# A change to a kernel

A Trainium2 kernel in raw Bass. Each change is traced through the code before it is run; then its result is given, and at the end why.

## The inputs

From the reference program:

~~~python
D_MODEL = 1024
BATCH = 1
SEQ = 512
DEPTH = 2
HEAD_DIM = 64
MIX_WIDTH = D_MODEL
ATT_Q_HEADS = (MIX_WIDTH // 2) // HEAD_DIM
ATT_KV_HEADS = 2
ATT_GROUP = ATT_Q_HEADS // ATT_KV_HEADS
ATT_WIDTH = ATT_Q_HEADS * HEAD_DIM
ATT_KV_WIDTH = ATT_KV_HEADS * HEAD_DIM
WINDOW = 128
BLOCK = 128
RWKV_HEADS = (MIX_WIDTH // 4) // HEAD_DIM
RWKV_WIDTH = RWKV_HEADS * HEAD_DIM
DECAY_LORA = 64
ICLR_LORA = 64
GATE_LORA = 128
RWKV_GN_EPS = 64e-5
CONV_WIDTH = MIX_WIDTH - ATT_WIDTH - RWKV_WIDTH
CONV_K = 3
ATT_PROJ_WIDTH = ATT_WIDTH + 2 * ATT_KV_WIDTH
RWKV_SIZES = (RWKV_WIDTH, RWKV_WIDTH, RWKV_WIDTH, DECAY_LORA, ICLR_LORA, GATE_LORA)
RWKV_PROJ_WIDTH = 3 * RWKV_WIDTH + DECAY_LORA + ICLR_LORA + GATE_LORA
CONV_PROJ_WIDTH = 3 * CONV_WIDTH
PROJ_WIDTH = ATT_PROJ_WIDTH + RWKV_PROJ_WIDTH + CONV_PROJ_WIDTH
D_FF = 2816
N_MOD = 9
EPS = 1e-6
DEPTH_2 = 1
DSA_PATTERNS = ((128, 1), (512, 4), (2048, 16))
DSA_GROUPS = 3
DSA_HEADS = 8
DSA_HEAD_DIM = 64
DSA_BLOCK = 128
def setup_inputs(seed=0):
    out = dict(first_inputs(seed))
    for name, value in second_inputs(seed + 1).items():
        if name != "x":
            out[name + "_2"] = value
    return out
def setup_inputs(seed=0):
    import zlib
    import numpy as np
    out = dict(_drawn_inputs(seed))
    spreads = {}
    factors = {'att_q_gain': 6.126,
     'att_k_gain': 6.606,
     'att_sinks': 3.67,
     'rwkv_w_w2': 8.0,
     'rwkv_a0': 3.192,
     'rwkv_a_w2': 3.246,
     'rwkv_gn_w': 3.021,
     'rwkv_gn_b': 8.0,
     'gdn_norm_w_2': 6.229,
     'w_up_a_2': 2.825}
    for name, (base, spread) in spreads.items():
        noise = np.random.default_rng([zlib.crc32(name.encode()), seed]).standard_normal(out[name].shape)
        drawn = base * np.exp(spread * noise) if base else spread * noise
        out[name] = jnp.asarray(drawn.astype(out[name].dtype))
    for name, factor in factors.items():
        out[name] = (out[name] * factor).astype(out[name].dtype)
    return out
~~~

## The kernel

This version passes the check below. Parts that the changes do not touch are left out, as marked.

~~~python
import math
from contextlib import ExitStack
import concourse.bass as bass
from concourse import mybir
F32 = mybir.dt.float32
F32R = mybir.dt.float32r
ALU = mybir.AluOpType
ACT = mybir.ActivationFunctionType
AX = mybir.AxisListType
P = 128
T = 512
D = 1024
# ... lines 13 to 45 left out
        self.group, self.chunk, self.out, self.phase = group, chunk, out, phase
# ... lines 47 to 62 left out
        self.eng, self.sem, self.n = eng, sem, 0
# ... lines 64 to 69 left out
HD = 64
NB = T // P
PAIRS = 4
# ... lines 73 to 75 left out
LEVELS = 5
S1, S2, O_BANK, E_BANK, LEVEL_BANK = 0, 1, 2, 3, 4
# ... lines 78 to 83 left out
LAYERS = DEPTH
# ... lines 85 to 88 left out
DILATION = (1, 4, 16)
VEC2 = {"norm": 8, "final": 8, "conv": 48, "gdn_norm": 1, "a_log": 1, "dt": 1}
VEC2_AT = {k: sum(list(VEC2.values())[:i]) for i, k in enumerate(VEC2)}
NVEC2 = sum(VEC2.values())
POOL_MIX = 12
MIX_ORDER = (4, 5, 0, 1, 2, 3, 6, 7, 8, 9, 10, 11, 12, 13, 14, 15, 16, 17, 18, 19)
ATT_SLOT = 7
GATES_BESIDE = 2
# ... lines 97 to 104 stand in the diff
        for f in (2 * l, 2 * l + 1):
            if f % 2:
# ... lines 107 to 121 left out
    with ExitStack() as ctx:
        def sb(name, shape, dt=F32):
            return ctx.enter_context(nc.sbuf_tensor(name, shape, dt))
        def sem(name):
            return ctx.enter_context(nc.semaphore(name))
# ... lines 127 to 158 left out
        def tiles(name, first, count, shape=None, dt=F32):
            used[0] = first * T
            assert first + count <= TT, name
            return place(name, shape or [P, count, T], dt)
# ... lines 163 to 204 left out
        d_bt = nc.alloc_sbuf_tensor_at("d_bt", [P, 2, 4, 2, HD], F32, offset=hn_lo_at + 4 * 4 * T)
        d_u = tiles("d_u", 42, 1, [P, 2, 2, HD])
        ds_q = [tiles(f"ds_q{g}", 4 * g, 4) for g in range(3)]
        ds_kv = [tiles(f"ds_kv{g}", 12 + 8 * g, 8) for g in range(2)]
        ds_v = [tiles(f"ds_v{g}", 16 + 8 * g, 4, [P, PAIRS, NB, P]) for g in range(2)]
        ds_s = tiles("ds_s", 28, 4, [P, 2, 4, 256])
        ds_p = tiles("ds_p", 32, 2)
# ... lines 212 to 228 stand in the diff
        gd_more = tiles("gd_more", 39, 1)
        gd_kt = tiles("gd_kt", 20, 4, [P, PAIRS, NB, P])
        gd_vt = tiles("gd_vt", 35, 4, [P, PAIRS, NB, P])
# ... lines 232 to 253 left out
        gd_decay = sb("gd_decay", [P, PAIRS, 2 * NB])
        gd_cols = sb("gd_cols", [P, 2, NB, 8])
# ... lines 256 to 261 left out
        ident = sb("ident", [P, P])
# ... lines 263 to 266 left out
        restart = sb("restart", [P, T])
# ... lines 268 to 280 left out
        ds_max = nc.alloc_sbuf_tensor_at("ds_max", [P, 3, T], F32, offset=rstd_at)
# ... lines 282 to 287 left out
        ps = ctx.enter_context(nc.psum_tensor("ps", [P, 8, T], F32))
# ... lines 289 to 295 left out
        gdu = Unit(group=LAYERS * NB // 2, chunk=2 * LAYERS * NB, out=LAYERS * NB, phase=LAYERS, per=2, pairs=4, xy=gd_xy, yf=gd_yf,
# ... lines 297 to 355 left out
        delta_ub = sem("delta_ub")
        delta_mc1 = sem("delta_mc1")
        delta_more = sem("delta_more")
        delta_mats = sem("delta_mats")
# ... lines 360 to 375 left out
        gd_e_logs = sem("gd_e_logs")
        gd_e_masked = sem("gd_e_masked")
        gd_exp_log = sem("gd_exp_log")
        gd_log_ready = sem("gd_log_ready")
        gd_log_spread = sem("gd_log_spread")
        gd_log_turned = sem("gd_log_turned")
        gd_normed = sem("gd_normed")
# ... lines 383 to 390 stand in the diff
        gd_tokens_b = sem("gd_tokens_b")
        gd_turned = sem("gd_turned")
# ... lines 393 to 399 left out
        dsa_mixed = sem("dsa_mixed")
# ... lines 401 to 404 left out
        dsa_v_turned = sem("dsa_v_turned")
        dsa_swapped = [sem("dsa_swapped_even"), sem("dsa_swapped_odd")]
# ... lines 407 to 413 stand in the diff
        ya_ready = sem("ya_ready")
        merged = sem("merged")
# ... lines 416 to 455 left out
        def half(c):
            return slice(HD * c, HD * c + HD)
# ... lines 458 to 460 left out
            return ps[:, LEVEL_BANK + 2 * a:LEVEL_BANK + 2 * a + 2].rearrange("p b (j k) -> p (b j) k", k=256)
        def heads4(ap, a):
# ... lines 463 to 469 stand in the diff
                for a in range(2):
                    if m == 0:
                        pool.wait_ge(delta_ub, 2 * G + a + 1)
                    if m >= 2:
# ... lines 474 to 479 stand in the diff
            pool.tensor_tensor(gd_ei[:].rearrange("p q j t -> p (q j) t"), e, masks4(UP, 8), ALU.mult).then_inc(gd_e_masked, 1)
            pool.tensor_tensor(e, e, masks4(PAIR_LOW, 8), ALU.mult).then_inc(gd_e_masked, 1)
        def dsa_tile(group, m):
            return ds_q[group][:, m:m + 1] if m < 4 else ds_kv[group % 2][:, m - 4:m - 3]
# ... lines 484 to 493 left out
        def _(sp):
            sp.dma_start(c_row[:], w["c"].broadcast_to([P, D])).then_inc(c_row_loaded, 16)
# ... lines 496 to 506 left out
            sp.dma_start(sinks[:], w["sinks"].broadcast_to([P, DEPTH, 8])).then_inc(vec_loaded, 16)
            for (kind, at, n, size), p0 in zip(phases, starts):
                if kind == "up" and at == (1, 0):
                    sp.wait_ge(mixed_ready, 1)
                    sp.dma_start(c_row[:], w["c"].broadcast_to([P, D])).then_inc(c_row_loaded, 16)
                def load(i, odd):
# ... lines 513 to 525 left out
                    sp.dma_start(w_raw[:, slot, 0:size], w[kind](at, i)).then_inc(raw_loaded[slot], 16)
# ... lines 527 to 541 left out
        def _(pool):
            def select(out_, pattern, base, cm, op, fill=0.0):
                pool.affine_select(out_, out_, pattern, op, fill, base=base, channel_multiplier=cm).then_inc(mask_step, 1)
                nstep[0] += 1
                pool.wait_ge(mask_step, nstep[0])
            def fill(ap, value):
                pool.memset(ap, value).then_inc(mask_step, 1)
                nstep[0] += 1
                pool.wait_ge(mask_step, nstep[0])
            nstep = [0]
            def make_masks(pool):
# ... lines 553 to 563 left out
                def compact(which, scale=1.0):
                    pool.tensor_tensor(mask[:, which], full[:, 0:HD], full[:, HD:P], ALU.add).then_inc(mask_step, 1)
                    nstep[0] += 1
                    pool.wait_ge(mask_step, nstep[0])
                    if scale != 1.0:
                        pool.tensor_scalar(mask[:, which], mask[:, which], scale, None, ALU.mult).then_inc(mask_step, 1)
# ... lines 570 to 595 left out
                pool.tensor_tensor(mask[:, EYE], ident[:, 0:HD], ident[:, HD:P], ALU.add).then_inc(mask_step, 1)
# ... lines 597 to 604 left out
                def own(ins):
                    n[0] += 1
                    ins.then_inc(mix_pool_own, 1)
                    pool.wait_ge(mix_pool_own, POOL_MIX * l + n[0])
# ... lines 609 to 625 left out
            def second_pool(pool):
# ... lines 627 to 630 left out
                fill(ds_mask[:], 0.0)
                select(ds_mask[:, 0:2 * P], [[-1, 2 * P]], P, 1, ALU.is_ge, NEG)
                select(ds_mask[:, 0:2 * P], [[1, 2 * P]], 0, -1, ALU.is_ge, NEG)
                m = ds_mask[:, 2 * P:3 * P]
                select(m, [[-1, P]], 0, 1, ALU.is_ge, NEG)
# ... lines 636 to 662 stand in the diff
                for n in range(first, last):
# ... lines 664 to 707 left out
        def norm_add(dve, n, j):
# ... lines 709 to 713 left out
            dve.tensor_tensor(rstd[:], sq[:, 0] if j == 1 else rstd[:], sq[:, j % 2], ALU.add).then_inc(sq_added, 1)
# ... lines 715 to 721 left out
        def norm_act(act, n, shift, last=False):
# ... lines 723 to 739 left out
        def norm_dve(dve, own, n, gain, scale, shift, rstd_done=False):
# ... lines 741 to 746 left out
            def low(j):
# ... lines 748 to 750 left out
                else:
                    dve.scalar_tensor_tensor(hn_lo[:, j], tmp[:, j % 2], shift[:, j:j + 1], hn_hi[:, j].bitcast(F32),
                                             ALU.add, ALU.subtract).then_inc(hn_ready, 1)
# ... lines 754 to 783 left out
        def pe_piece(pe, p, slot, K, tiles, x_hi, x_lo, ready, by_k=False, weights=None):
# ... lines 785 to 789 left out
            def products(t, k):
# ... lines 791 to 794 left out
                bank = main[slot][t]
# ... lines 796 to 929 left out
        def att_scores_pe(pe, l, u):
            n, pair, U = u // 2, u % 2, 8 * l + u
# ... lines 932 to 1042 left out
        def narrow_pe(pe, p, ready=None, tiles=2, by_k=False, guests=None):
            slot = p % 2
            pe.wait_ge(w_lo_ready, p + 1)
            def free(t):
                if t == 0:
                    pe.wait_ge(act_evac, p)
                else:
                    pe.wait_ge(dve_evac, p)
            def products(t, k):
                col = (k * tiles + t) * P
                wh, wl = w_hi[:, slot, col:col + P], w_lo[:, slot, col:col + P]
                pe.matmul(ps[:, t], wh, hn_hi[:, k], start=(k == 0), stop=False)
                pe.matmul(ps[:, t], wh, hn_lo[:, k], start=False, stop=False)
                last = pe.matmul(ps[:, t], wl, hn_hi[:, k], start=False, stop=(k == KD - 1))
                if k == KD - 1:
                    last.then_inc(first_done if t < tiles - 1 else piece_done, 1)
            if by_k:
                for t in range(tiles):
                    free(t)
                for k in range(KD):
                    if ready:
                        ready(k)
                    for t in range(tiles):
                        products(t, k)
                for t in range(tiles):
                    guests(t)
            else:
                for t in range(tiles):
                    free(t)
                    for k in range(KD):
                        products(t, k)
                    if guests:
                        guests(t)
# ... lines 1076 to 1079 left out
        def project_pe(pe, kind, at, n, first_wait=None, tiles=2, by_k=False):
# ... lines 1081 to 1095 left out
        def project_act(act, kind, at, n, size, dest, group=None):
# ... lines 1097 to 1103 left out
        def project_dve(dve, kind, at, n, size, dest, group=None):
            p0 = start_of[kind, at]
            def piece(i, odd):
# ... lines 1107 to 1109 left out
                dve.tensor_copy(unshuffle(dest[:, bass.ds(2 * i + 1, 1), :], group), in_order(main[s][1], group)).then_inc(dve_evac, 1)
# ... lines 1111 to 1113 left out
        def dsa_scores_pe(pe, a, u):
            n, pair, U = u // 2, u % 2, A0 + 8 * a + u
# ... lines 1116 to 1132 left out
        def dsa_pv_pe(pe, a, u):
            n, pair, U = u // 2, u % 2, A0 + 8 * a + u
# ... lines 1135 to 1165 left out
        def dsa_masked_dve(dve, own, a, u):
# ... lines 1167 to 1175 left out
            dve.scalar_tensor_tensor(s, scores, HD ** -0.5, m.unsqueeze(1).broadcast_to([P, 4, wide]),
                                     ALU.mult, ALU.add).then_inc(att_masked, 1)
# ... lines 1178 to 1181 left out
        def dsa_rope_dve(dve, own, f, m):
# ... lines 1183 to 1190 left out
            dve.tensor_tensor(x, x, ds_t[:, m % 2], ALU.add).then_inc(dsa_roped, 1)
# ... lines 1192 to 1199 left out
        def dsa_turned_act(act, a, u):
            U = A0 + 8 * a + u
# ... lines 1202 to 1205 left out
        def dsa_out_act(act, a, u):
            n, pair, U = u // 2, u % 2, A0 + 8 * a + u
# ... lines 1208 to 1213 left out
        def first_evac_act(act, p, dest, group=None, func=ACT.Copy):
            act.wait_ge(first_done, narrow_at(p) + 1)
            act.activation(unshuffle(dest, group), in_order(ps[:, 0], group), func).then_inc(act_evac, 1)
        def second_evac_dve(dve, p, dest, group=None):
            dve.wait_ge(piece_done, p + 1)
            dve.tensor_copy(unshuffle(dest, group), in_order(ps[:, 1], group)).then_inc(dve_evac, 1)
        def whole(p):
            return (p, p % 2), size_of(p)
        def square_sums_pe(pe):
            for half_ in range(4):
                pe.wait_ge(gd_squared, half_ + 1)
                for i in range(2):
                    j, first = 2 * (half_ % 2) + i, 64 if half_ < 2 else 32
# ... lines 1227 to 1229 left out
                last.then_inc(gd_sums, 1)
        def gd_columns_pe(pe):
            pe.wait_ge(gd_rows_ready, 1)
            pe.wait_ge(gd_roots, 1)
            sources = ((gd_rows[0:8, 0], 0), (gd_more[32:40, 0], 32), (gd_rows[32:40, 0], 32))
            for which, (row, at) in enumerate(sources):
                for n in range(NB):
                    col = 32 * which + 8 * n
                    last = pe.matmul(ps[:, 2, col:col + 8], row[:, n * P:(n + 1) * P], ident[at:at + 8, at:at + 8], start=True, stop=True)
                if which == 0:
# ... lines 1240 to 1304 stand in the diff
        def merge_gate(pe, p0, i, odd, ks):
            slot = (p0 + odd) % 2
            bank = merge_bank(p0, i, odd, 0)
            for k in ks:
                wh, wl = w_hi[:, slot, k * P:(k + 1) * P], w_lo[:, slot, k * P:(k + 1) * P]
                pe.matmul(bank, wh, hn_hi[:, k], start=(k == 0), stop=False)
                pe.matmul(bank, wh, hn_lo[:, k], start=False, stop=False)
                pe.matmul(bank, wl, hn_hi[:, k], start=False, stop=(k == KD - 1))
        def second_pe(pe):
            nn = 3 * LAYERS * KD
            for f in range(4):
                p0 = start_of["dsa_in", f] if f < 3 else start_of["gdn_in", 0]
                for i in range(6):
                    first = f == 0 and i == 0
                    narrow_pe(pe, p0 + i, (lambda k: pe.wait_ge(hn_ready, nn + k + 1)) if first else None, by_k=first,
                              guests=lambda t: dsa_guests_pe(pe, f, 2 * i + t))
# ... lines 1321 to 1323 left out
            for which in range(2):
                for group in range(3):
                    for n in range(NB):
                        last = pe.matmul(ps[0:8, 2 + 3 * which + group, n * P:(n + 1) * P], ds_stat[:, group, which, n], ident[:],
                                         start=True, stop=True)
            last.then_inc(dsa_stat_turned, 1)
            pz, pg = start_of["dsa_z", 0], start_of["gdn_z", 0]
            narrow_pe(pe, pz)
# ... lines 1332 to 1348 stand in the diff
                pe.wait_ge(w_lo_ready, p + 1)
                pe.wait_ge(act_evac, p - 1)
                pe.wait_ge(dve_evac, p - 1)
                first = p0 == start_of["merge", 0] and isinstance(i, int) and i == 0
                merge_gate(pe, p0, i, odd, range(GATES_BESIDE, KD) if first else range(KD))
                if y_ready:
                    y_ready()
                bank = merge_bank(p0, i, odd, 1)
                for k in range(4):
                    wh, wl = (x[:, slot, (KD + k) * P:(KD + k + 1) * P] for x in (w_hi, w_lo))
                    pe.matmul(bank, wh, y_hi[:, k], start=(k == 0), stop=False)
                    pe.matmul(bank, wh, y_lo[:, k], start=False, stop=False)
                    last = pe.matmul(bank, wl, y_hi[:, k], start=False, stop=(k == 3))
                last.then_inc(piece_done, 1)
            def y_sums():
                pe.wait_ge(delta_o_ready, OUTS)
                pe.wait_ge(delta_state, STATES)
# ... lines 1366 to 1374 stand in the diff
                merge(i, i % 2, start_of["merge", 0], ya_hi, ya_lo, None if i else y_sums)
            steps(pe, KD, lambda i, odd: merge(i, odd, start_of["merge", 1], yb_hi, yb_lo,
# ... lines 1377 to 1385 left out
            for t in range(2):
                for k in range(KD):
                    col = (2 * k + t) * P
                    wh, wl = w_hi[:, slot, col:col + P], w_lo[:, slot, col:col + P]
                    bank = main[slot][t]
# ... lines 1391 to 1400 left out
        def second_act(act):
# ... lines 1402 to 1428 left out
            pz, pg, pm = start_of["dsa_z", 0], start_of["gdn_z", 0], start_of["merge", 0]
# ... lines 1430 to 1432 left out
            act.activation(gd_k[:], gd_k[:], ACT.Silu).then_inc(act_own, 1)
            split_act(act, *whole(pz))
            act.wait_ge(act_own, 1)
            for h in range(2):
                act.activation(gd_kq[:, 0, 2 * h:2 * h + 2], gd_kq[:, 1, 2 * h:2 * h + 2], ACT.Square).then_inc(gd_squared, 1)
# ... lines 1438 to 1441 left out
            act.activation(gd_rows[32:40, 2], ps[32:40, 0], ACT.Relu, bias=v2("dt")[32:40]).then_inc(act_evac, 1)
            act.wait_ge(act_evac, p + 1)
            act.activation(gd_rows[32:40, 1], gd_rows[32:40, 1], ACT.Exp, scale=-1.0).then_inc(act_own, 1)
            act.wait_ge(act_own, 2)
            act.activation(gd_rate[32:40], v2("a_log")[32:40], ACT.Exp)
            act.activation(gd_rows[32:40, 1], gd_rows[32:40, 1], ACT.Ln, bias=ones[32:40, 0:1]).then_inc(gd_softplus, 1)
            act.wait_ge(dsa_shifted, 1)
            act.activation(ds_max[0:8], ds_max[0:8], ACT.Exp).then_inc(dsa_exp_shifted, 1)
            split_act(act, *whole(pz + 1))
            for h in range(2):
                act.wait_ge(gd_sums, h + 1)
                act.activation(gd_kq[:, 0, 2 * h:2 * h + 2], gd_k[:, 2 * h:2 * h + 2], ACT.Square).then_inc(gd_squared, 1)
            first_evac_act(act, pz, ds_z[:, 0:1])
            split_act(act, *whole(pg))
            act.wait_ge(gd_sums, 4)
# ... lines 1457 to 1460 left out
            act.activation(gd_rows[32:40, 1], ps[32:40, 2], ACT.Sqrt, bias=eps[32:40]).then_inc(gd_roots, 1)
# ... lines 1462 to 1465 left out
            act.activation(gd_neglog[:].rearrange("p n h -> p (n h)"), ps[:, 2, 16 * NB:24 * NB], ACT.Copy, scale=-1.0).then_inc(gd_log_ready, 1)
            act.wait_ge(gd_log_ready, 1)
            gd_e_act(act, 0)
            act.wait_ge(gd_conv, 4 * 6)
            act.activation(gd_q[:], gd_v[:], ACT.Silu).then_inc(act_own, 1)
            act.wait_ge(dve_evac, pz + 2)
            act.wait_ge(act_evac, pz + 2)
            act.activation(ds_z[:], ds_z[:], ACT.Silu).then_inc(dsa_z_ready, 1)
            first_evac_act(act, pg, gz(0).rearrange("p (a t) -> p a t", a=1), func=ACT.Silu)
            split_act(act, *whole(pm))
            first_evac_act(act, pg + 1, gz(2).rearrange("p (a t) -> p a t", a=1), func=ACT.Silu)
            act.wait_ge(dve_evac, pg + 2)
            act.activation(gz(1), gz(1), ACT.Silu)
            act.activation(gz(3), gz(3), ACT.Silu).then_inc(act_own, 1)
            act.activation(warm[:], eps[:], ACT.Exp)
            gd_delta_act(act)
# ... lines 1482 to 1487 stand in the diff
                def piece(i, odd):
                    s = (p0 + odd) % 2
                    split_act(act, *ahead(p0, KD, MERGE, i, odd))
                    if part == 0 and i == 0:
                        act.wait_ge(gd_y_sums, 1)
                        act.activation(gd_roots_y[:], ps[:, 4:8], ACT.Sqrt, bias=gd_eps[:], scale=1.0 / HD).then_inc(gd_y_roots, 1)
                    if part == 0 and 2 <= i < 6:
# ... lines 1495 to 1528 left out
        def gd_conv_dve(dve, i):
# ... lines 1530 to 1533 left out
            for back in range(4):
                for t in range(2):
                    c = c0[:, t, back:T]
                    raw = gd_raw[:, 2 * (i % 2) + t, 0:T - back]
# ... lines 1538 to 1540 left out
                    else:
                        last = dve.scalar_tensor_tensor(c, raw, tap, c, ALU.mult, ALU.add)
# ... lines 1543 to 1566 stand in the diff
            norm_dve(dve, own, 3 * LAYERS, v2("norm", 0, 8), None, None)
# ... lines 1568 to 1589 left out
            pz, pg, pm = start_of["dsa_z", 0], start_of["gdn_z", 0], start_of["merge", 0]
# ... lines 1591 to 1619 left out
            own(dve.tensor_tensor(r[:, 3], r[:, 0], r[:, 1], ALU.add))
            own(dve.tensor_tensor(r[:, 3], r[:, 3], r[:, 2], ALU.add))
            own(dve.reciprocal(r[:, 3], r[:, 3]))
# ... lines 1623 to 1655 stand in the diff
            dve.wait_ge(ya_high, 1)
            dve.tensor_tensor(ya_lo[:], ds_q[0][:], ya_hi[:].bitcast(F32), ALU.subtract).then_inc(ya_ready, 1)
            for part in range(2):
                p0 = start_of["merge", part]
                if part:
                    dve.wait_ge(dve_evac, p0)
                def piece(i, odd):
# ... lines 1663 to 1680 left out
                    else:
                        dve.tensor_tensor(mg_g[:, s], mg_g[:, s], main[s][1], ALU.mult).then_inc(mg_step, 1)
                        dve.wait_ge(mg_step, i + 1)
                        dve.tensor_tensor(mj, mj, mg_g[:, s], ALU.add).then_inc(dve_evac, 1)
# ... lines 1685 to 1722 left out
        def mix_pe(pe, l):
            v = l + 1
            p0 = start_of["mix_in", (l, 0)]
            for i in range(MIX_TILES // 2):
                narrow_pe(pe, p0 + i, (lambda k: pe.wait_ge(hn_ready, (3 * l + 1) * KD + k + 1)) if i == 0 else None, by_k=i == 0,
                          guests=lambda t: att_guests_pe(pe, l, 2 * i + t))
# ... lines 1729 to 1739 left out
            def turn(which):
# ... lines 1741 to 1745 left out
                pe.wait_ge(factors_ready, 5 * l + 2 + which)
                src = rw_ed if which else rw_a
# ... lines 1748 to 1763 left out
            def out_products(i, ks, ts=(0, 1)):
                slot = (p1 + i) % 2
                for t in ts:
                    bank = out_bank(p1, i, t)
# ... lines 1768 to 1774 left out
            def beside_chunk(i):
                if i == 0:
                    pe.wait_ge(w_lo_ready, p1 + 1)
                    pe.wait_ge(others_lo, len(OTHERS) * v)
                    pe.wait_ge(delta_xy_ready, 4 * LEVELS * (rwu[l].group + 2))
# ... lines 1780 to 1807 left out
        def mats_pe(pe, d, s, ready=None):
# ... lines 1809 to 1812 left out
            for a in range(2):
# ... lines 1814 to 1816 left out
                def low(hp, j, c):
                    tok = slice(n * P + HD * c, n * P + HD * c + HD)
# ... lines 1819 to 1821 left out
                def up(hp, j, c):
                    tok = slice(n * P + HD * c, n * P + HD * c + HD)
# ... lines 1824 to 1826 left out
                def more(hp, j, c):
                    tok = slice(n * P + HD * c, n * P + HD * c + HD)
# ... lines 1829 to 1852 left out
        def read_more(pe, d, s, a, hp, j, c):
            n, j0 = d.block(s, a)
            tok = slice(n * P + HD * c, n * P + HD * c + HD)
# ... lines 1856 to 1945 left out
        def read_pe(pe, d, s, i):
            n, c = d.place(s, i)
            C = d.chunk + d.per * s + i
            tok = slice(n * P + HD * c, n * P + HD * c + HD)
# ... lines 1950 to 1962 left out
        def solve_pe(pe, d, s, i):
# ... lines 1964 to 1966 left out
            for j in range(d.pairs):
                a, jj = d.head(i, j)
                for hp in range(2):
                    bank, at = d.u_from(hp, j)
# ... lines 1971 to 2014 left out
        def u_act(act, d, s, i):
# ... lines 2016 to 2018 left out
            src = ps[half(c), S2, 256:512] if d.pairs == 2 else ps[half(c), S1:S1 + 2, 256:512]
            dst = d.u[half(c)].rearrange("p h j t -> p (h j t)" if d.pairs == 2 else "p h j t -> p h (j t)")
# ... lines 2021 to 2072 left out
        def rw_delta_act(act, d):
            for m in range(LEVELS):
# ... lines 2075 to 2077 left out
                if m in (1, 2):
                    act.wait_ge(rw_turned, 3 * d.phase + m + 1)
                    dest = rw_bt if m == 1 else rw_kt
                    act.activation(dest[:].rearrange("p a b c -> p a (b c)"), ps[:, 0:2], ACT.Copy).then_inc(rw_tokens_a, 1)
# ... lines 2082 to 2143 left out
        def spread_pe(pe, s):
            if s:
                pe.wait_ge(gd_e_logs, s)
            for q in range(4):
                for j in range(2):
                    for c in range(2):
                        at = (2 * q + j) * HD
                        tok = slice(s * P + HD * c, s * P + HD * c + HD)
# ... lines 2152 to 2154 left out
        def gd_e_act(act, s):
            act.wait_ge(gd_log_spread, s + 1)
            if s:
                act.wait_ge(delta_start, 2 * (gdu.group + s))
# ... lines 2159 to 2163 left out
            last.then_inc(gd_e_logs, 1)
            act.wait_ge(gd_e_logs, s + 1)
            act.activation(gd_e[:], gd_e[:], ACT.Exp, scale=-1.0).then_inc(gd_e_ready, 1)
        def gd_masks_dve(dve, s):
# ... lines 2168 to 2170 left out
            for a in range(2):
# ... lines 2172 to 2175 left out
                dve.tensor_tensor(um, raw[:, :, HD:3 * HD].rearrange("p h (w t) -> p h w t", w=2),
                                  heads4(gd_ei[:], a).unsqueeze(2).broadcast_to([P, 4, 2, HD]), ALU.mult).then_inc(delta_ub, 1)
# ... lines 2178 to 2183 left out
                dve.tensor_tensor(xy, xy, masks4(EYE, 8), ALU.add).then_inc(delta_start, 1)
        def gd_delta_pe(pe):
            d = gdu
            mats_pe(pe, d, 0, lambda a: pe.wait_ge(gd_normed, a + 1))
# ... lines 2188 to 2191 left out
            for it in range(3):
                gd_item_pe(pe, it)
            for m in range(LEVELS):
# ... lines 2195 to 2206 stand in the diff
                solve_pe(pe, d, s, 0)
                level_v_pe(pe, d, s + 1, 0)
# ... lines 2209 to 2216 stand in the diff
                read_pe(pe, d, s, 1)
                level_v_pe(pe, d, s + 1, 2)
# ... lines 2219 to 2227 left out
            pe.wait_ge(gd_e_logs, NB)
# ... lines 2229 to 2252 left out
                out_act(act, d, NB - 1, i)
        def gd_delta_dve(dve, own):
# ... lines 2255 to 2267 stand in the diff
                level_dve(dve, d, s + 1, 1)
                rhs_dve(dve, own, d, s, 1)
# ... lines 2270 to 2276 left out
        def mix_act(act, l):
# ... lines 2278 to 2282 left out
            def exps(u):
                U, pair = 8 * l + u, u % 2
# ... lines 2285 to 2290 left out
                act.activation(att_es[:, pair], att_dd[:, pair], ACT.Exp).then_inc(att_exp, 1)
# ... lines 2292 to 2297 left out
            def out(u):
                n, pair, U = u // 2, u % 2, 8 * l + u
# ... lines 2300 to 2407 left out
        def mix_dve(dve, own, l):
# ... lines 2409 to 2417 left out
            def masked(u):
                U, pair = 8 * l + u, u % 2
# ... lines 2420 to 2535 left out
            def out_piece(i, odd):
# ... lines 2537 to 2547 left out
                for t in range(2):
                    hj = h[:, bass.ds(2 * i + t, 1), :].rearrange("p a t -> p (a t)")
                    src = tmp[:, s] if t == 0 else out_bank(p1, i, 1)
# ... lines 2551 to 2604 left out
    for at, tile in enumerate((2, 4, 3, 5, 0, 1)):
        columns[conv + at * P:conv + (at + 1) * P] = np.arange(conv + tile * P, conv + (tile + 1) * P)
    return np.concatenate([columns[m * P:(m + 1) * P] for m in MIX_ORDER])
def mix_rows():
# ... lines 2609 to 2612 left out
def host_vec(g):
    import numpy as np
    col = lambda v, n: v.reshape(DEPTH, n, P).transpose(2, 0, 1)
    parts = {
# ... lines 2617 to 2703 left out
        def piece(at, i, ap=aps[name]):
# ... lines 2705 to 2710 left out
~~~

## The check

Each version is built for the chip and then run in the instruction-level simulator with its race detector on. The run must end, and the outputs must be finite and agree with the reference within bounds. A version can fail by a data race, a semaphore race, a deadlock, NaN or inf, wrong values, a read of memory that it has not written, or a refusal by the build. The simulator fills memory that was never written with NaN and refuses most reads of bytes that still belong to an earlier tile.

## Change 1, to the kernel above

~~~diff
--- before.py
+++ after.py
@@ -97,8 +97,7 @@
 SUM_COLS = 72
 RECURRENT = (4, 5)
 OTHERS = (0, 1, 2, 3, 6, 7)
-GD_ITEMS = (("values", 0), ("values", 1), ("values", 2), ("values", 3), ("decays", 0), ("keys", 0), ("keys", 1), ("decays", 1),
-            ("keys", 2), ("keys", 3), ("decays", 2), ("decays", 3))
+GD_ITEMS = (("values", 0), ("values", 1), ("values", 2), ("values", 3), ("keys", 0), ("keys", 1), ("keys", 2), ("keys", 3))
 def program(nc, w, out):
     phases = []
     for l in range(LAYERS):
@@ -212,17 +211,17 @@
         ds_table = tiles("ds_table", 34, 2)
         ds_t = tiles("ds_t", 36, 2)
         ds_mask = tiles("ds_mask", 38, 1, [P, 3 * P])
-        sel_mix = tiles("sel_mix", 39, 1, [P, PAIRS, P])
         ds_z = tiles("ds_z", 28, 4)
         ds_sums = tiles("ds_sums", 35, 4)
-        ds_turned = [tiles("ds_turned0", 12, 2), tiles("ds_turned1", 14, 2)]
+        row_spread = [tiles("row_spread0", 35, 4), tiles("row_spread1", 12, 4)]
+        mix_rows = nc.dram_tensor("mix_rows", (8, 3, T), F32, kind="Internal").ap()
+        gd_head_rows = nc.dram_tensor("gd_head_rows", (3, 8, T), F32, kind="Internal").ap()
         gd_raw = tiles("gd_raw", 34, 4)
         gd_conv_out = [tiles(name, at, 4) for name, at in (("gd_q", 20), ("gd_k", 24), ("gd_v", 40))]
         gd_q, gd_k, gd_v = gd_conv_out
         gd_kq = tiles("gd_kq", 12, 8, [P, 2, PAIRS, T])
         gd_rows = tiles("gd_rows", 32, 3, [P, 3, T])
         sel_head = tiles("sel_head", 44, 1, [P, 8, HD])
-        sel_pair = tiles("sel_pair", 45, 1, [P, PAIRS, P])
         gd_kbg = tiles("gd_kbg", 4, 4)
         gd_qd = tiles("gd_qd", 8, 4)
         gd_y = gd_qd
@@ -383,8 +382,8 @@
         gd_roots = sem("gd_roots")
         gd_rows_ready = sem("gd_rows_ready")
         gd_softplus = sem("gd_softplus")
-        gd_spread = sem("gd_spread")
         gd_k_normed = sem("gd_k_normed")
+        gd_decayed = sem("gd_decayed")
         gd_k_rooted = sem("gd_k_rooted")
         gd_squared = sem("gd_squared")
         gd_sums = sem("gd_sums")
@@ -407,7 +406,10 @@
         dsa_shifted = sem("dsa_shifted")
         dsa_stat_turned = sem("dsa_stat_turned")
         dsa_weights = sem("dsa_weights")
-        dsa_weights_spread = sem("dsa_weights_spread")
+        rows_out = sem("rows_out")
+        row_spread_in = [sem(f"row_spread_in{i}") for i in range(2)]
+        gd_decays_in = [sem("gd_decays_in_read"), sem("gd_decays_in_key")]
+        gd_read_ready = sem("gd_read_ready")
         dsa_z_ready = sem("dsa_z_ready")
         ya_f_ready = sem("ya_f_ready")
         ya_high = sem("ya_high")
@@ -463,7 +465,7 @@
             return ap[:, 2 * a:2 * a + 2].rearrange("p q j t -> p (q j) t")
         def masks4(which, n=4):
             return mask[:, which:which + 1].broadcast_to([P, n, HD])
-        def delta_pool(pool, d, s):
+        def delta_pool(pool, d, s, beside=None):
             G = d.group + s
             for m in range(LEVELS):
                 i = LEVELS * G + m
@@ -474,6 +476,46 @@
                         pool.wait_ge(delta_v1_summed, 4 * (i - 2) + 2 * a + 2)
                     pool.tensor_tensor(heads4(d.bt[:, m % 2], a), heads4(d.ub(G % 2), a), masks4(LEVEL + m),
                                        ALU.mult).then_inc(delta_bt_ready, 1)
+                if beside and m < LEVELS - 1:
+                    beside(m)
+        def mix_spread_pool(pool, at, group):
+            rows = mix_rows[:, group].rearrange("(a h j) t -> a h j t", a=2, h=2)
+            for hp in range(2):
+                for a in range(2):
+                    pool.dma_start(row_spread[at][half(hp), 2 * a:2 * a + 2],
+                                   rows[a, hp:hp + 1].broadcast_to([HD, 2, T])).then_inc(row_spread_in[at], 16)
+        def head_spread_pool(pool, dest, which, landed):
+            rows = gd_head_rows[which].rearrange("(j h) t -> h j t", h=2)
+            for hp in range(2):
+                pool.dma_start(dest[half(hp)], rows[hp:hp + 1].broadcast_to([HD, PAIRS, T])).then_inc(landed, 16)
+        def spread_rows_pool(pool):
+            pool.wait_ge(dsa_weights, 1)
+            pool.dma_start(mix_rows[:], ds_max[0:8]).then_inc(rows_out, 16)
+            pool.wait_ge(rows_out, 16)
+            mix_spread_pool(pool, 0, 0)
+            pool.wait_ge(gd_sums, 4)
+            mix_spread_pool(pool, 1, 1)
+            pool.wait_ge(gd_roots, 1)
+            pool.dma_start(gd_head_rows[1], gd_rows[0:8, 0]).then_inc(rows_out, 16)
+            pool.dma_start(gd_head_rows[2], restart[32:40]).then_inc(rows_out, 16)
+            pool.wait_ge(dsa_mixed, 1)
+            mix_spread_pool(pool, 0, 2)
+            pool.wait_ge(gd_k_rooted, 1)
+            pool.dma_start(gd_head_rows[0], gd_rows[32:40, 1]).then_inc(rows_out, 16)
+            pool.wait_ge(rows_out, 64)
+            pool.wait_ge(dsa_mixed, 2)
+            head_spread_pool(pool, row_spread[1], 0, row_spread_in[1])
+            head_spread_pool(pool, gd_kbg, 2, gd_decays_in[1])
+            gd_e_pool(pool, 0)
+            pool.wait_ge(dsa_mixed, 3)
+            head_spread_pool(pool, row_spread[0], 1, row_spread_in[0])
+            head_spread_pool(pool, gd_qd, 2, gd_decays_in[0])
+        def gated_pool(pool):
+            pool.wait_ge(dsa_z_ready, 1)
+            pool.tensor_tensor(ds_q[0][:], ds_q[0][:], ds_z[:], ALU.mult).then_inc(ya_f_ready, 1)
+        def gd_read_pool(pool, j):
+            pool.wait_ge(gd_decays_in[0], 32)
+            pool.tensor_tensor(gd_qd[:, j], gd_kq[:, 1, j], gd_qd[:, j], ALU.mult).then_inc(gd_read_ready, 1)
         def gd_e_pool(pool, s):
             pool.wait_ge(gd_e_ready, s + 1)
             e = gd_e[:].rearrange("p q j t -> p (q j) t")
@@ -636,27 +678,19 @@
                 sub = T // DILATION[2]
                 m = m.rearrange("p (r i) -> p r i", i=sub)
                 select(m, [[sub, P // sub], [0, sub]], sub - 1, -1, ALU.is_ge, NEG)
-                fill(sel_mix[:], 0.0)
-                sm = sel_mix[:].rearrange("p j (h i) -> p j h i", h=2)
-                for pair in range(2):
-                    select(sm[:, 2 * pair:2 * pair + 2], [[-1, 2], [-2, 2], [0, HD]], -4 * pair, 1, ALU.not_equal, 1.0)
                 pool.memset(pool_mark[:], 0.0).then_inc(masks_ready, 1)
                 fill(sel_sum[:], 0.0)
                 fill(sel_sum[0:HD, SUM_COLS:SUM_COLS + 1], 1.0)
                 fill(sel_sum[HD:P, SUM_COLS + 1:SUM_COLS + 2], 1.0)
                 fill(gd_eps[:], EPS * HD * EPS)
                 fill(sel_head[:], 0.0)
-                fill(sel_pair[:], 0.0)
                 for first in (0, 32, 64):
                     select(sel_head[:], [[-1, 8], [0, HD]], -first, 1, ALU.not_equal, 1.0)
-                    if first < 64:
-                        select(sel_pair[:].rearrange("p j (h i) -> p j h i", h=2), [[-2, PAIRS], [-1, 2], [0, HD]], -first, 1,
-                               ALU.not_equal, 1.0)
                 pool.memset(pool_mark[:], 0.0).then_inc(masks_ready, 1)
-                pool.wait_ge(dsa_weights_spread, 6)
-                gd_e_pool(pool, 0)
+                spread_rows_pool(pool)
+                gated_pool(pool)
                 for s in range(NB):
-                    delta_pool(pool, gdu, s)
+                    delta_pool(pool, gdu, s, None if s else lambda m: gd_read_pool(pool, m))
                     if s < NB - 1:
                         gd_e_pool(pool, s + 1)
             def load_ada(first, last):
@@ -1240,65 +1274,29 @@
                     last.then_inc(gd_log_turned, 1)
                     pe.wait_ge(gd_log_turned, 1)
             last.then_inc(gd_log_turned, 1)
-        def gd_key_spreads_pe(pe):
-            pe.wait_ge(gd_k_rooted, 1)
-            pe.wait_ge(gd_log_ready, 1)
-            pe.wait_ge(gd_e_logs, 1)
-            for h in range(2):
-                if h:
-                    pe.wait_ge(dsa_mixed, 5)
-                for i in range(2):
-                    last = pe.matmul(ps[:, 2 + 2 * h + i], sel_pair[32:40, 2 * h + i], gd_rows[32:40, 1], start=True, stop=True)
-                last.then_inc(gd_spread, 1)
-            for h in range(2):
-                if h:
-                    pe.wait_ge(gd_k_normed, 1)
-                else:
-                    pe.wait_ge(dsa_mixed, 6)
-                for i in range(2):
-                    last = pe.matmul(ps[:, (2 if h else 6) + i], sel_pair[0:8, 2 * h + i], gd_rows[0:8, 0], start=True, stop=True)
-                last.then_inc(gd_spread, 1)
         def gd_item_bank(it):
-            return E_BANK if it == len(GD_ITEMS) - 1 else it % 3
+            return it % 3
         def gd_item_pe(pe, it):
             kind, n = GD_ITEMS[it]
             bank = gd_item_bank(it)
-            if it >= 3 and bank != E_BANK:
+            if it >= 3:
                 pe.wait_ge(gd_tokens_b, it - 2)
             for b in range(NB):
                 dst = ps[:, bank, b * P:(b + 1) * P]
-                if kind == "decays":
-                    last = pe.matmul(dst, sel_pair[32:40, b], restart[32:40, n * P:(n + 1) * P], start=True, stop=True)
-                else:
-                    src = gd_q if kind == "values" else gd_k
-                    last = pe.transpose(dst, src[:, n, b * P:(b + 1) * P], ident[:])
+                src = gd_q if kind == "values" else gd_k
+                last = pe.transpose(dst, src[:, n, b * P:(b + 1) * P], ident[:])
             last.then_inc(gd_turned, 1)
         def gd_item_dve(dve, own, it):
             kind, n = GD_ITEMS[it]
             bank = gd_item_bank(it)
             dve.wait_ge(gd_turned, it + 1)
-            if kind == "decays":
-                tok = slice(n * P, (n + 1) * P)
-                src = ps[:, bank].rearrange("p (j t) -> p j t", t=P)
-                own(dve.tensor_copy(gd_decay[:, :, 2 * n:2 * n + 2], src.rearrange("p j (c i) -> p j c i", i=HD)[:, :, :, HD - 1]))
-                dve.tensor_tensor(gd_kbg[:, :, tok], gd_kq[:, 0, :, tok], src, ALU.mult)
-                dve.tensor_tensor(gd_qd[:, :, tok], gd_kq[:, 1, :, tok], src, ALU.mult).then_inc(gd_tokens_b, 1)
-            else:
-                dest, which = (gd_vt, 0) if kind == "values" else (gd_kt, 1)
-                by_head = lambda ap: ap.rearrange("p n (h t) -> p n h t", h=2)
-                dve.tensor_tensor(by_head(dest[:, n]), by_head(ps[:, bank].rearrange("p (n t) -> p n t", t=P)),
-                                  gd_cols[:, which, :, 2 * n:2 * n + 2].unsqueeze(3).broadcast_to([P, NB, 2, HD]),
-                                  ALU.mult).then_inc(gd_tokens_b, 1)
-        def mix_bank(part):
-            return 4 + 2 * (part % 2)
-        def mix_spread_pe(pe, part):
-            group, h = part // 2, part % 2
-            pe.wait_ge(dsa_weights, 1)
-            if part >= 2:
-                pe.wait_ge(dsa_mixed, part - 1)
-            for i in range(2):
-                last = pe.matmul(ps[:, mix_bank(part) + i], sel_mix[0:8, 2 * h + i], ds_max[0:8, group], start=True, stop=True)
-            last.then_inc(dsa_weights_spread, 1)
+            dest, which = (gd_vt, 0) if kind == "values" else (gd_kt, 1)
+            by_head = lambda ap: ap.rearrange("p n (h t) -> p n h t", h=2)
+            dve.tensor_tensor(by_head(dest[:, n]), by_head(ps[:, bank].rearrange("p (n t) -> p n t", t=P)),
+                              gd_cols[:, which, :, 2 * n:2 * n + 2].unsqueeze(3).broadcast_to([P, NB, 2, HD]),
+                              ALU.mult).then_inc(gd_tokens_b, 1)
+        def gd_decayed_dve(dve, j):
+            dve.tensor_tensor(gd_kbg[:, j], gd_kq[:, 0, j], gd_kbg[:, j], ALU.mult).then_inc(gd_decayed, 1)
         def merge_bank(p0, i, odd, t):
             first = p0 == start_of["merge", 0] and isinstance(i, int) and i == 0
             return main[(p0 + odd) % 2][1 - t if first else t]
@@ -1332,17 +1330,11 @@
             pe.wait_ge(dsa_shifted, 1)
             pe.wait_ge(masks_ready, 3)
             square_sums_pe(pe)
-            def spread_parts(parts):
-                for part in parts:
-                    mix_spread_pe(pe, part)
-            def key_factors():
-                spread_parts((5,))
-                gd_key_spreads_pe(pe)
-            narrow_pe(pe, pz + 1, guests=lambda t: None if t else spread_parts((0, 1)))
+            narrow_pe(pe, pz + 1)
             gd_columns_pe(pe)
             spread_pe(pe, 0)
-            narrow_pe(pe, pg, guests=lambda t: spread_parts((4,) if t else (2, 3)))
-            narrow_pe(pe, pg + 1, guests=lambda t: None if t else key_factors())
+            narrow_pe(pe, pg)
+            narrow_pe(pe, pg + 1)
             gd_delta_pe(pe)
             def merge(i, odd, p0, y_hi, y_lo, y_ready=None):
                 p, slot = p0 + i, (p0 + odd) % 2
@@ -1366,9 +1358,8 @@
                 pe.wait_ge(gd_y_squared, 1)
                 for j in range(4):
                     pe.matmul(ps[:, 4 + j], blk[:], gd_kq[:, 0, j], start=True, stop=False, skip_group_check=True)
-                    for hp in range(2):
-                        last = pe.matmul(ps[half(hp), 4 + j], sel_head[64:72, 2 * j + hp], gd_rows[64:72, 0], start=False, stop=True,
-                                         skip_group_check=True)
+                    last = pe.matmul(ps[:, 4 + j], sel_head[64:72, 2 * j:2 * j + 2].rearrange("p h i -> p (h i)"), gd_rows[64:72, 0],
+                                     start=False, stop=True, skip_group_check=True)
                 last.then_inc(gd_y_sums, 1)
                 pe.wait_ge(ya_ready, 1)
             for i in range(KD):
@@ -1482,6 +1473,7 @@
             act.wait_ge(delta_state, STATES)
             act.wait_ge(delta_o_ready, OUTS)
             act.activation(gd_kq[:, 0], gd_y[:], ACT.Square).then_inc(gd_y_squared, 1)
+            act.wait_ge(ya_f_ready, 1)
             act.activation(ya_hi[:], ds_q[0][:], ACT.Copy).then_inc(ya_high, 1)
             for part in range(2):
                 p0 = start_of["merge", part]
@@ -1543,24 +1535,19 @@
                 last.then_inc(gd_conv, 1)
                 if back < 3:
                     dve.wait_ge(gd_conv, 4 * i + back + 1)
-        def mix_dve_part(dve, own, part):
-            group, h = part // 2, part % 2
-            w = ps[:, mix_bank(part):mix_bank(part) + 2]
-            o = ds_q[group][:, 2 * h:2 * h + 2]
-            y = ds_q[0][:, 2 * h:2 * h + 2]
-            dve.wait_ge(dsa_weights_spread, part + 1)
+        def mix_group_dve(dve, own, group):
+            at = 1 if group == 1 else 0
+            w, y, o, d = row_spread[at], ds_q[0], ds_q[group], DILATION[group]
+            dve.wait_ge(row_spread_in[at], 128 if group == 2 else 64)
             if group == 0:
-                dve.tensor_tensor(y, y, w, ALU.mult).then_inc(dsa_mixed, 1)
+                dve.tensor_tensor(y[:], y[:], w[:], ALU.mult).then_inc(dsa_mixed, 1)
                 return
-            d = DILATION[group]
-            t = ds_turned[h]
-            natural = lambda ap: ap.rearrange("p j (i r) -> p j i r", r=d)
-            for j in range(2):
-                last = dve.tensor_tensor(t[:, j].rearrange("p (i r) -> p i r", r=d), o[:, j].rearrange("p (r i) -> p i r", r=d),
-                                         w[:, j].rearrange("p (i r) -> p i r", r=d), ALU.mult)
-            last.then_inc(dsa_mixed, 1)
-            dve.wait_ge(dsa_mixed, part + 1)
-            own(dve.tensor_tensor(y, y, t[:], ALU.add))
+            for j in range(PAIRS):
+                by_token = w[:, j].rearrange("p (i r) -> p i r", r=d)
+                last = dve.tensor_tensor(by_token, o[:, j].rearrange("p (r i) -> p i r", r=d), by_token, ALU.mult)
+            own(last)
+            dve.wait_ge(dsa_mixed, group)
+            dve.tensor_tensor(y[:], y[:], w[:], ALU.add).then_inc(dsa_mixed, 1)
         def second_dve(dve, own):
             dve.wait_ge(vec2_loaded, 16)
             dve.wait_ge(masks_ready, 1)
@@ -1623,33 +1610,27 @@
             dve.tensor_tensor(mx, mx, r[:, 3:4].broadcast_to([8, 3, T]), ALU.mult).then_inc(dsa_weights, 1)
             second_evac_dve(dve, pz, ds_z[:, 1:2])
             split_dve(dve, *whole(pg))
-            mix_dve_part(dve, own, 0)
-            mix_dve_part(dve, own, 1)
             dve.wait_ge(gd_roots, 1)
             dve.reciprocal(g_rows[:, 1], g_rows[:, 1]).then_inc(gd_k_rooted, 1)
+            mix_group_dve(dve, own, 0)
             second_evac_dve(dve, pz + 1, ds_z[:, 3:4])
             split_dve(dve, *whole(pg + 1))
-            mix_dve_part(dve, own, 2)
-            mix_dve_part(dve, own, 3)
+            mix_group_dve(dve, own, 1)
+            mix_group_dve(dve, own, 2)
             second_evac_dve(dve, pg, gz(1).rearrange("p (a t) -> p a t", a=1))
-            mix_dve_part(dve, own, 4)
-            mix_dve_part(dve, own, 5)
+            dve.wait_ge(row_spread_in[1], 96)
+            dve.tensor_tensor(gd_k[:], gd_k[:], row_spread[1][:], ALU.mult).then_inc(gd_k_normed, 1)
+            dve.wait_ge(row_spread_in[0], 160)
+            dve.wait_ge(gd_k_normed, 1)
             for b in range(2):
-                k = gd_k[:, 2 * b:2 * b + 2]
-                dve.wait_ge(gd_spread, b + 1)
-                dve.tensor_tensor(k, k, ps[:, 2 + 2 * b:4 + 2 * b], ALU.mult).then_inc(gd_k_normed, 1)
-            for b in range(2):
-                at = 2 if b else 6
-                dve.wait_ge(gd_spread, b + 3)
-                dve.wait_ge(gd_k_normed, b + 1)
-                dve.tensor_tensor(gd_kq[:, 0, 2 * b:2 * b + 2], gd_k[:, 2 * b:2 * b + 2], ps[:, at:at + 2], ALU.mult).then_inc(gd_normed, 1)
+                pair = slice(2 * b, 2 * b + 2)
+                dve.tensor_tensor(gd_kq[:, 0, pair], gd_k[:, pair], row_spread[0][:, pair], ALU.mult).then_inc(gd_normed, 1)
             split_dve(dve, *whole(pm))
-            dve.wait_ge(dsa_z_ready, 1)
-            dve.tensor_tensor(ds_q[0][:], ds_q[0][:], ds_z[:], ALU.mult).then_inc(ya_f_ready, 1)
             own(dve.memset(state_p[:], 0.0))
             dve.memset(state[:], 0.0).then_inc(delta_state, 1)
             second_evac_dve(dve, pg + 1, gz(3).rearrange("p (a t) -> p a t", a=1))
             dve.wait_ge(act_own, 3)
+            dve.wait_ge(ya_f_ready, 1)
             gd_delta_dve(dve, own)
             dve.wait_ge(delta_o_ready, OUTS)
             dve.wait_ge(delta_state, STATES)
@@ -2195,12 +2176,11 @@
                 level_v_pe(pe, d, 0, m)
                 if m == 1:
                     spread_pe(pe, 1)
-                if m == LEVELS - 1:
-                    pe.wait_ge(gd_e_logs, 2)
-                for it in ((3, 4), (5, 6), (7, 8), (9, 10), (11,))[m]:
-                    gd_item_pe(pe, it)
+                gd_item_pe(pe, m + 3)
                 level_x_pe(pe, d, 0, m)
-            pe.wait_ge(gd_tokens_b, len(GD_ITEMS) - 1)
+            pe.wait_ge(gd_tokens_b, len(GD_ITEMS))
+            pe.wait_ge(gd_decayed, PAIRS)
+            pe.wait_ge(gd_read_ready, PAIRS)
             for s in range(NB - 1):
                 read_pe(pe, d, s, 0)
                 mats_pe(pe, d, s + 1)
@@ -2209,8 +2189,6 @@
                 update_pe(pe, d, s, 0)
                 level_x_pe(pe, d, s + 1, 0)
                 level_v_pe(pe, d, s + 1, 1)
-                if s == 0:
-                    pe.wait_ge(gd_tokens_b, len(GD_ITEMS))
                 if s < NB - 2:
                     spread_pe(pe, s + 2)
                 level_x_pe(pe, d, s + 1, 1)
@@ -2255,13 +2233,17 @@
             d = gdu
             gd_masks_dve(dve, 0)
             for m in range(LEVELS):
-                for it in ((0, 1), (2, 3), (4, 5), (6, 7), (8, 9, 10))[m]:
+                if m == 0:
+                    dve.wait_ge(gd_decays_in[1], 32)
+                    dve.wait_ge(gd_normed, 2)
+                    own(dve.tensor_copy(gd_decay[:], gd_kbg[:].rearrange("p j (c i) -> p j c i", i=HD)[:, :, :, HD - 1]))
+                else:
+                    gd_decayed_dve(dve, m - 1)
+                for it in ((0,), (1, 2), (3, 4), (5, 6), (7,))[m]:
                     gd_item_dve(dve, own, it)
                 level_dve(dve, d, 0, m)
             for s in range(NB - 1):
                 rhs_dve(dve, own, d, s, 0)
-                if s == 0:
-                    gd_item_dve(dve, own, len(GD_ITEMS) - 1)
                 gd_masks_dve(dve, s + 1)
                 state_dve(dve, d, s, 0)
                 level_dve(dve, d, s + 1, 0)
~~~

### Trace

1. The hunks in order.
 - `GD_ITEMS` goes from 12 to 8: four "values", four "keys".
 - Tiles: `sel_mix` (39), `ds_turned` (12 to 15) and `sel_pair` (45) go. `row_spread0` (35 to 38), `row_spread1` (12 to 15) and DRAM tensors `mix_rows` (8,3,T) and `gd_head_rows` (3,8,T) come.
 - Semaphores: `gd_spread` and `dsa_weights_spread` go. `gd_decayed`, `rows_out`, `row_spread_in[2]`, `gd_decays_in[2]` and `gd_read_ready` come.
 - Pool: `delta_pool` takes `beside`; new DMA broadcasts, `gated_pool` and `gd_read_pool`.
 - Pool masks: the builds of `sel_mix` and `sel_pair` go.
 - PE: spread matmuls in banks 2 to 7 and "decays" items go. The y-sum uses one 128-column matmul instead of two 64-column ones.
 - ACT: a wait on `ya_f_ready`.
 - DVE: `mix_group_dve`, normalisation from `row_spread`, `gd_decayed_dve`, a new item schedule.

2. Head order. The old `sel_mix` selected p = 4·pair + j + 2h. The new `"(a h j) t -> a h j t"` gives head 4a+2h+j into `[half(hp), 2a:2a+2]`: equal. The old `sel_pair` selected p = first + 2j + h. The new `"(j h) t -> h j t"` gives 2j+h: equal. Sources [1,2,T] and [1,4,T] broadcast to [64,2,T] and [64,4,T], matching the destinations. Each later destination dimension stays inside its partition, as the Trainium skill requires of the SBUF side of a DMA.

3. DMA counts. `rows_out`: one DMA then wait 16; three more then wait 64, the full total. `row_spread_in[0]`: 4 DMAs = 64, 4 more = 128, 2 more = 160. Can later DMAs help meet 64? The group 2 DMAs follow `pool.wait_ge(dsa_mixed, 1)`, which DVE raises after its own wait for 64; the next follow `dsa_mixed` 3, after the wait for 128. `row_spread_in[1]`: 64, then 96 issued after `dsa_mixed` 2. Each `gd_decays_in` reaches 32 once. A full count means that the data landed, so no partial sum satisfies a wait.

4. Does the first write of `row_spread0` hit live bytes? Tiles 35 to 38 were `gd_raw`, `ds_mask` and `ds_sums`. The four-row `r` of the softmax fits `ds_sums`; its last read is the multiply carrying `.then_inc(dsa_weights, 1)`, and Pool waits on that. The convolution instructions are on the same DVE queue; their exact place is left out, but `ds_sums` overlays `gd_raw` already. `gd_vt`, also 35 to 38, is first written in item 0, after DVE's `gd_normed` multiplies and `dve.wait_ge(gd_normed, 2)`.

5. `row_spread1` is `gd_kq[:, 0]`. ACT writes squares there and PE sums them; `pool.wait_ge(gd_sums, 4)` precedes the DMA. Later DVE writes `gd_kq[:, 0, pair]` over it. Its last reader is `gd_k *= row_spread[1]`, closed by `dve.wait_ge(gd_k_normed, 1)`. The reload of `row_spread[1]` follows `dsa_mixed` 2, whose add reads the products of group 1.

6. `gd_kbg` (4 to 7) overlays `ds_q[1]`, and `gd_qd` (8 to 11) overlays `ds_q[2]`. Pool fills `gd_kbg` after `dsa_mixed` 2 and `gd_qd` after `dsa_mixed` 3; the group products reading `ds_q[group]` come before those increments. Closed.

7. Are `gd_rows[0:8, 0]` and `restart[32:40]` written before Pool's DMA, which waits only `gd_roots`? PE additionally waits `gd_rows_ready` for the row. The DVE body after `dsa_weights`, as far as it is printed, increments no `gd_rows_ready`. If DVE raises it, that is earlier on the queue than `dsa_weights`, which Pool waited for first; DVE is strict FIFO. If ACT writes the rows, it is most likely before the Sqrt carrying `gd_roots`. The writer lines are left out, so a small doubt remains. `gd_rows[32:40, 1]` is covered by `gd_k_rooted`.

8. Mixing arithmetic. Group 0: y *= w. Groups 1 and 2: `by_token` is both an input and the output at the same addresses, then `own(last)` and a wait for `dsa_mixed` at 1 and 2 before y is added to. Same-engine read-after-write needs a semaphore, and these supply it. `gated_pool` touches y after `dsa_mixed` 3 and `dsa_z_ready`; ACT's `ya_hi` now waits `ya_f_ready`, and DVE waits it before the delta.

9. Pool cycle? Pool waits `dsa_weights`, `gd_sums` 4, `gd_roots`, `dsa_mixed` 1, `gd_k_rooted`, `dsa_mixed` 2, then `gd_e_ready` 1, then `dsa_mixed` 3. DVE does `gd_k_rooted` before group 0, and groups 1 and 2 need only DMAs issued before `gd_e_pool(0)`. `gd_e_ready` needs PE's `spread_pe(pe, 0)`, which precedes `narrow_pe(pe, pg)` and needs no mixing. `narrow_pe(pe, pg)` needs the evacuation of pz+1, which DVE does after group 0. `dsa_z_ready` needs that same evacuation. No cycle shows.

10. Waits lost with PE blocks. `gd_key_spreads_pe` waited `gd_log_ready` before reusing bank 2. Can item 2 now overwrite bank 2 under ACT's read for `gd_neglog`? PE's `narrow_pe(pe, pg + 1)` waits `act_evac` for pg, which ACT issues after its `gd_log_ready` wait. In addition `gd_normed` follows the 160 count, whose DMAs follow `gd_e_pool(0)`. Closed twice. `spread_pe(1)` and `spread_pe(2)` wait `gd_e_logs` themselves, and bank 3 has no item any more. The removed `dsa_weights_spread` 6 in front of `gd_e_pool(0)` guarded the selector `sel_mix`, which is gone; `ds_max` has left by `rows_out` 64.

11. Item loop. PE issues 0 to 2, then item m+3 at level m, waiting `gd_tokens_b` m+1. DVE does (0), (1,2), (3,4), (5,6), (7).
 - m=0: item 3 needs 1 token, given before `level_dve` 0.
 - m=2: item 5 needs 3, given at DVE m=1; DVE's items 3 and 4 need `gd_turned` 5, issued by PE m=1.
 - m=3: DVE's item 6 needs `gd_turned` 7, issued by PE before `level_x_pe` 3, needing only 4 tokens.
 - m=4: item 7 needs 5 tokens; its DVE work gives 8.
 Banks it%3 are reused only after the token of it−3. Values read `gd_q`, keys read `gd_k` after `gd_normed` 2.

12. Decay copy. `gd_kbg` viewed as [P,4,8,64] at i=63 gives [P,4,8], the shape of `gd_decay`. It waits both DMAs and `own` orders it before the in-place multiplies at m=1 to 4, so `gd_decayed` reaches 4 = `PAIRS`. Pool's `beside(m)` runs for m=0 to 3, so `gd_read_ready` reaches 4. PE waits both before `read_pe`. Pool operands are SBUF only, legal for GpSimd.

13. The y-sum: `sel_head[64:72, 2j:2j+2]` flattens to [8,128], contiguous; output partition 64h+i takes head 2j+h, as before, added to the `blk` group in the same bank.

14. Weighing. No printed line gives a fault. The riskiest new access is Pool's reload of tiles 12 to 15 and 35 to 38 while other engines reuse them; `pool.wait_ge(gd_sums, 4)`, `dsa_weights` and the `dsa_mixed` waits close it. The remaining doubt is the unseen writers of step 7 and of the tile map. The forecast is a pass.

Verdict before the run: it passes the check (chance of passing: 80 in 100).

### Result

The version passed the check.

## Why change 1 passed

A near version failed with a data race:

~~~text
RaceCondition: Single-core race (core 0)
WRITE(gd_um_119) without proper synchronization with prior op READ(ds_z_103) which is Pool instruction #235, but this WRITE is only synchronized with Pool instructions through #230.
Prior Instruction I-1635 :  PL TensorTensor wait:S[dsa_z_ready]>=1 out=[dt.float32@ds_q0_91_set:[[2048, 128], [1, 2048]]] in=[dt.float32@ds_q0_91_set:[[2048, 128], [1, 2048]], dt.float32@ds_z_103_set:[[2048, 128], [1, 2048]]] op=AluOpType.mult  update:S[ya_f_ready]++1
[cut]
~~~

From that version to this one:

~~~diff
--- before.py
+++ after.py
@@ -466,5 +466,5 @@
         def masks4(which, n=4):
             return mask[:, which:which + 1].broadcast_to([P, n, HD])
-        def delta_pool(pool, d, s):
+        def delta_pool(pool, d, s, beside=None):
             G = d.group + s
             for m in range(LEVELS):
@@ -477,4 +477,6 @@
                     pool.tensor_tensor(heads4(d.bt[:, m % 2], a), heads4(d.ub(G % 2), a), masks4(LEVEL + m),
                                        ALU.mult).then_inc(delta_bt_ready, 1)
+                if beside and m < LEVELS - 1:
+                    beside(m)
         def mix_spread_pool(pool, at, group):
             rows = mix_rows[:, group].rearrange("(a h j) t -> a h j t", a=2, h=2)
@@ -512,6 +514,7 @@
             pool.wait_ge(dsa_z_ready, 1)
             pool.tensor_tensor(ds_q[0][:], ds_q[0][:], ds_z[:], ALU.mult).then_inc(ya_f_ready, 1)
+        def gd_read_pool(pool, j):
             pool.wait_ge(gd_decays_in[0], 32)
-            pool.tensor_tensor(gd_qd[:], gd_kq[:, 1], gd_qd[:], ALU.mult).then_inc(gd_read_ready, 1)
+            pool.tensor_tensor(gd_qd[:, j], gd_kq[:, 1, j], gd_qd[:, j], ALU.mult).then_inc(gd_read_ready, 1)
         def gd_e_pool(pool, s):
             pool.wait_ge(gd_e_ready, s + 1)
@@ -688,5 +691,5 @@
                 gated_pool(pool)
                 for s in range(NB):
-                    delta_pool(pool, gdu, s)
+                    delta_pool(pool, gdu, s, None if s else lambda m: gd_read_pool(pool, m))
                     if s < NB - 1:
                         gd_e_pool(pool, s + 1)
@@ -1628,4 +1631,5 @@
             second_evac_dve(dve, pg + 1, gz(3).rearrange("p (a t) -> p a t", a=1))
             dve.wait_ge(act_own, 3)
+            dve.wait_ge(ya_f_ready, 1)
             gd_delta_dve(dve, own)
             dve.wait_ge(delta_o_ready, OUTS)
@@ -2177,5 +2181,5 @@
             pe.wait_ge(gd_tokens_b, len(GD_ITEMS))
             pe.wait_ge(gd_decayed, PAIRS)
-            pe.wait_ge(gd_read_ready, 1)
+            pe.wait_ge(gd_read_ready, PAIRS)
             for s in range(NB - 1):
                 read_pe(pe, d, s, 0)
~~~

The place most likely to break is the moved gate. The old kernel ran `dve.tensor_tensor(ds_q[0][:], ds_q[0][:], ds_z[:], ALU.mult)` on DVE, ahead of `gd_delta_dve` on one queue. The change gives it to Pool in `gated_pool`, so that order is gone.

The near version's message names a WRITE to `gd_um` against Pool's READ of `ds_z` in I-1635, #235, with the writer synchronized only through #230. So the two share bytes; the placement of `gd_um` is left out. The write is likely the `um` product in `gd_masks_dve`, which uses `gd_ei`. Its knowledge of Pool likely ends at the second `gd_e_masked` increment of `gd_e_pool(pool, 0)`: two `head_spread_pool` calls issue four DMAs (231 to 234), and the gate is then 235.

Here `dve.wait_ge(ya_f_ready, 1)` stands before `gd_delta_dve(dve, own)`, and Pool's multiply itself raises `ya_f_ready`, on completion. The rule, from the message and the skill's overview: engines run independently, and reuse of bytes across engines needs a semaphore. The other edits split Pool's read-decay product into one multiply per pair, run beside the levels of `delta_pool`, and raise PE's wait on it to `PAIRS`; the message does not concern them.

On a chip. No chip run of this version is shown, and a pass in the simulator leaves that open.

The trace in hindsight. The forecast was right. Step 8 came nearest: it notes that DVE waits `ya_f_ready` "before the delta", but ties this to `ds_q[0]` and never to `ds_z` being overlaid by `gd_um`. Step 14 names the reload of tiles 12 to 15 and 35 to 38 as riskiest, while the near run broke at the gate.

The DMA totals 64, 128, 160, 96 and 32, the item schedule giving 8 tokens, and both counts of 4 recount.

Step 4's list of what tiles 35 to 38 held is incomplete: `ds_table` (34 and 35) and `ds_t` (36 and 37) lie there too. Step 4 (the place of `r`), step 7 (the writers of `gd_rows` and `restart`) and step 10 (what the removed wait on `dsa_weights_spread` guarded) rested on left-out lines; the pass settles these doubts for the checker.

To carry over. When an instruction moves from one engine to another, list every later write over its operands' bytes, including those of overlaid tiles, that the old engine's queue together with its own waits protected, and find the wait on its completion that replaces that order.
